# A change to a kernel

A Trainium2 kernel in Tile. Each change is traced through the code before it is run; then its result is given, and at the end why.

## The inputs

From the reference program:

~~~python
D_MODEL = 1024
BATCH = 1
SEQ = 512
DEPTH = 1
CTX_LEN = 256
GRID_W = 64
NORM_EPS = 1e-6
RW_HEAD = 64
RW_HEADS = D_MODEL // RW_HEAD
RW_DIM = RW_HEADS * RW_HEAD
RW_DECAY_LORA = 64
RW_AAA_LORA = 64
RW_GATE_LORA = 128
RW_GN_EPS = 64e-5
RW_COLS = 3 * RW_DIM + 2 * RW_DECAY_LORA + 2 * RW_AAA_LORA + RW_GATE_LORA
RW_SPLITS = (RW_DIM, 2 * RW_DIM, 3 * RW_DIM, 3 * RW_DIM + 2 * RW_DECAY_LORA, 3 * RW_DIM + 2 * RW_DECAY_LORA + 2 * RW_AAA_LORA)
SSM_DIM = 2 * D_MODEL
SSM_HEAD = 64
SSM_HEADS = SSM_DIM // SSM_HEAD
SSM_GROUPS = 4
SSM_HPG = SSM_HEADS // SSM_GROUPS
SSM_STATE = 128
SSM_CONV = 5
SSM_CHUNK = 128
SSM_BC = SSM_GROUPS * SSM_STATE
SSM_CONV_DIM = SSM_DIM + 2 * SSM_BC
SSM_COLS = SSM_DIM + SSM_CONV_DIM + 2 * SSM_HEADS
GATE_COLS = 2 * D_MODEL
N_IN = RW_COLS + SSM_COLS + GATE_COLS
IN_SPLITS = (RW_COLS, RW_COLS + SSM_COLS)
N_EXPERTS = 16
EXPERT_FF = 1024
EC_CAPACITY = 2
F32 = jnp.float32
kernel_name = 'hybrid_rwkv7_mamba2_ec_moe_dit_block'
~~~

The reference program's inputs, by name, type and shape:

~~~text
x: float32 [1, 512, 1024]
c: float32 [1, 1024]
ctx: float32 [1, 256, 1024]
c_ctx: float32 [1024]
ada_w: float32 [1, 1024, 6144]
ada_b: float32 [1, 6144]
norm1_pre: float32 [1, 1024]
norm1_post: float32 [1, 1024]
norm2_pre: float32 [1, 1024]
norm2_post: float32 [1, 1024]
w_in: float32 [1, 1024, 10688]
rw_mu: float32 [1, 2, 3456]
rw_w0: float32 [1, 2, 1024]
rw_w2: float32 [1, 2, 64, 1024]
rw_a0: float32 [1, 2, 1024]
rw_a2: float32 [1, 2, 64, 1024]
rw_g2: float32 [1, 128, 1024]
rw_kk: float32 [1, 1024]
rw_ka: float32 [1, 1024]
rw_rk: float32 [1, 16, 64]
rw_ln_w: float32 [1, 1024]
rw_ln_b: float32 [1, 1024]
ssm_conv_w: float32 [1, 3072, 5]
ssm_conv_b: float32 [1, 3072]
ssm_dt_bias: float32 [1, 2, 32]
ssm_a_log: float32 [1, 2, 32]
ssm_d: float32 [1, 32]
ssm_norm: float32 [1, 2048]
proj_a: float32 [1, 1024, 1024]
proj_b: float32 [1, 2048, 1024]
w_out: float32 [1, 1024, 1024]
router: float32 [1, 1024, 16]
exp_w1: float32 [1, 16, 1024, 1024]
exp_w3: float32 [1, 16, 1024, 1024]
exp_w2: float32 [1, 16, 1024, 1024]
~~~

## The kernel

This version passes the check below. Parts that the changes do not touch are left out, as marked.

~~~python
import itertools
import math
from contextlib import ExitStack
import concourse.bass as bass
import concourse.tile as tile
from concourse import mybir
F32 = mybir.dt.float32
F32R = mybir.dt.float32r
BF = mybir.dt.bfloat16
I32 = mybir.dt.int32
AF = mybir.ActivationFunctionType
OP = mybir.AluOpType
AX = mybir.AxisListType
# ... lines 14 to 16 left out
SEQ = 512
# ... lines 18 to 44 left out
ST = (0, 0, 2, 2, 2, 2, 2, 2, 1, 1, 0, 0, 0, 0, 0, 0)
# ... lines 46 to 78 left out
class Block:
    def __init__(self, tc, A, out):
        self.tc, self.nc, self.A, self.out = tc, tc.nc, A, out
    def consts(self, ctx):
# ... lines 83 to 85 left out
        self.ident = c.tile([128, 128], F32, name="ident")
# ... lines 87 to 97 left out
    def params(self, stage, ps, tag, g):
# ... lines 99 to 101 left out
        for name, ap in g:
# ... lines 103 to 105 left out
            where.append((name, r, n))
# ... lines 107 to 109 left out
        pt = ps.tile([128, 512], F32, name="pt", tag=tag, bufs=4)
        nc.tensor.transpose(pt[:, :r], stage[:r, :], self.ident[:r, :r])
# ... lines 112 to 128 left out
    def ada_rows(self, pool, psum, condT, g, m, tag, bufs):
        nc, A = self.nc, self.A
        ps = psum.tile([128, 512], F32, name="adaps", tag=tag, bufs=bufs)
        w = A["ada_w"][0]
        wt = []
        def load(kt):
            t = pool.tile([128, 2048], F32, name="adaw", tag="adaw", bufs=8 if g == 0 else 2)
            nc.sync.dma_start(t, w[kt * 128:(kt + 1) * 128, g * 2048:(g + 1) * 2048])
            wt.append(t)
# ... lines 138 to 142 left out
        for kt in range(KT):
            if kt + ahead < KT:
                load(kt + ahead)
            for q in range(4):
                nc.tensor.matmul(ps[32 * q:32 * q + m, :], condT[:, kt, :m], wt[kt][:, q * 512:(q + 1) * 512],
                                 start=(kt == 0), stop=(kt == KT - 1), skip_group_check=True, tile_position=(0, 32 * q))
# ... lines 149 to 152 left out
    def mod_T(self, psum, rows, tag, bufs):
        nc = self.nc
        pt = psum.tile([128, 4, 4, 32], F32, name="modT", tag=tag, bufs=bufs)
        for b in range(4):
            nc.tensor.transpose(pt[:, b].rearrange("p q r -> p (q r)"), rows[:, b * 128:(b + 1) * 128], self.ident)
        return pt
    def phase0(self, hl, hc):
# ... lines 160 to 165 left out
        with tc.tile_pool(name="p0", bufs=1) as p, tc.tile_pool(name="p0p", bufs=1, space=PSUM) as ps:
# ... lines 167 to 170 left out
            for name, src, nt in (("xl", A["x"], 4), ("xc", A["ctx"], 2)):
                for i in range(nt):
                    t = p.tile([128, D], F32, name=f"{name}{i}")
                    nc.scalar.dma_start(t, src[0, i * 128:(i + 1) * 128, :])
                    xn.append(t)
# ... lines 176 to 202 left out
            cut = slice(0, SEQ), slice(SEQ, TOK)
            for kt in range(KT):
                for r, t0, nt, _, _ in both:
                    pt = ps.tile([128, 512], F32, name="hT", tag="hT", bufs=4)
                    for i in range(nt):
                        nc.tensor.transpose(pt[:, i * 128:(i + 1) * 128], xn[t0 + i][:, kt * 128:(kt + 1) * 128], self.ident)
# ... lines 209 to 225 left out
            for kt in range(KT):
                for r, t0, nt, H, L in both:
# ... lines 228 to 230 left out
                    nc.scalar.activation(x, x, AF.Identity, bias=m[1], scale=m[0])
                    (nc.vector if r or kt % 4 == 3 else nc.gpsimd).tensor_sub(L[:, kt, :], x, H[:, kt, :].bitcast(F32))
                if kt == 4:
                    self.first.append(self.load_w(3200, 128))
    def late_params(self, pool, ps):
        A = self.A
        stage = pool.tile([128, 776], F32, name="stage", tag="t1", bufs=2)[:, :128]
        self.finish(self.params(stage, ps, "ra", [
            ("npre2", A["norm2_pre"]), ("w0", A["rw_w0"]), ("a0", A["rw_a0"]), ("kk", A["rw_kk"]), ("ka", A["rw_ka"]),
            ("rk", A["rw_rk"]), ("lnw", A["rw_ln_w"]), ("lnb", A["rw_ln_b"]), ("cb", A["ssm_conv_b"]), ("snorm", A["ssm_norm"])]))
# ... lines 241 to 264 left out
    def inproj_g(self, n, ctx, w):
# ... lines 266 to 269 left out
        for j, (w_, H) in enumerate(((hi, 0), (hi, 1), (lo, 0))):
# ... lines 271 to 279 left out
    def shift(self, dst, off, pl, pc, blk):
# ... lines 281 to 283 left out
        if pc is not None:
            parts.append((dst[:, 0:CTX], pc, CTX))
        for o, ps, n in parts:
# ... lines 287 to 289 left out
    def columns(self, t):
        t = t[:, 0:128].bitcast(I32)
        self.nc.gpsimd.iota(t, pattern=[[1, 128]], base=0, channel_multiplier=-1)
        return t
    def masks(self):
        nc, c = self.nc, self.c
        with self.tc.tile_pool(name="mk", bufs=1) as m:
            jp = self.columns(m.tile([128, 128], F32, name="jp"))
            nc.vector.tensor_scalar(self.ident, jp, 0.0, None, op0=OP.is_equal)
            si = m.tile([128, 128], I32, name="si")
# ... lines 300 to 302 left out
            nc.vector.tensor_copy(df, jp[:, 0:64])
# ... lines 304 to 307 left out
            nc.vector.tensor_scalar(mk[:, 0, 0], df, 0.0, None, op0=OP.is_gt)
            nc.vector.tensor_scalar(mk[:, 0, 1], df, 0.0, None, op0=OP.is_ge)
            nc.vector.tensor_scalar(mk[0:64, 1, 0], sf[0:64], 63.0, None, op0=OP.is_gt)
# ... lines 311 to 317 left out
    def setup1(self, pool, tp):
# ... lines 319 to 326 left out
        for i, n in enumerate(("w0", "a0")):
            nc.vector.tensor_scalar(self.wa[:, i], P[n][:, 0:16], 0.5, None, op0=OP.mult)
        nc.vector.memset(self.half, 0.5)
        self.pcs, self.PC = (self.const(192).rearrange("p (b d s) -> p b d s", d=2, s=12) for _ in range(2))
# ... lines 331 to 341 left out
    def zeros(self, pool):
        self.zb = pool.tile([128, 512], BF, name="zb")
        self.nc.vector.memset(self.zb, 0.0)
    def setup_conv(self, pool, tags):
        self.us, self.ctags = [], tags[1:]
        for i in range(2):
            u = pool.tile([128, 776], F32, name=f"u{i}", tag=tags[0], bufs=2)
            self.nc.gpsimd.memset(u, 0.0)
            self.us.append(u)
# ... lines 351 to 367 left out
    def low_in(self, pool, i, x, y):
        nc = self.nc
        H = [slice(0, 64), slice(64, 128)]
# ... lines 371 to 387 left out
    def conv(self, pool, b, w):
# ... lines 389 to 400 left out
        nc.scalar.activation(acc[:, s:s + n], u[:, s:s + n], AF.Identity, bias=P["cb"][:, b:b + 1], scale=cw[:, b, 0:1])
# ... lines 402 to 411 left out
    def zgate(self, pool, b, w, tag="zg", bufs=1):
        nc = self.nc
        z = b < 16
        pl, _ = yield from self.inproj_g(128, False, w)
# ... lines 416 to 425 left out
    def filler(self, pool, blocks):
# ... lines 427 to 442 left out
        for i, k in enumerate(blocks):
# ... lines 444 to 459 left out
    def rw_in(self, pool, z):
# ... lines 461 to 467 left out
        for j, (x, p) in enumerate(blocks):
# ... lines 469 to 471 left out
            else:
# ... lines 473 to 475 left out
                t.append(tile(TOK if x else SEQ, {8: "k", 16: "v", 0: "r"}[x]))
                self.shift(t[-1], CTX if x else 0, pl, pc, x + p)
                if x == 0:
                    self.kvr.append(t)
# ... lines 480 to 518 left out
        return ps.tile([128, SEQ], F32, name="ra", tag="ra"), ps.tile([128, CTX], F32, name="rac", tag="ra")
    def rw_head(self, pool, ps, p, f):
# ... lines 521 to 524 left out
        H = [slice(0, 64), slice(64, 128)]
        for i, n in enumerate(("rw_w2", "rw_a2")):
# ... lines 527 to 531 left out
        for d, h in enumerate(H):
# ... lines 533 to 537 left out
        for i0, n in ((0, 4), (4, 2)):
            pt = ps.tile([128, 4, 128], F32, name="pvt", tag="ra")
            for i in range(n):
                nc.tensor.transpose(pt[:, i], v[:, (i0 + i) * 128:(i0 + i + 1) * 128], self.ident)
# ... lines 542 to 554 left out
        nc.scalar.activation(rn, rn, AF.Ln)
        nc.scalar.activation(rn, rn, AF.Exp, scale=-0.5)
# ... lines 557 to 559 left out
    def rw_elem(self, pool, ps, p, d, f):
# ... lines 561 to 566 left out
        def low(i, bias):
            o = tile(TOK, "sa"[i], 1 + i)
            h = slice(64 * d, 64 * d + 64)
            pl, pc = self.two(ps)
            x = self.low[i, d]
            for q, c in ((pl, slice(CTX, TOK)), (pc, slice(0, CTX))):
# ... lines 573 to 575 left out
            nc.scalar.activation(o[:, CTX:], pl, AF.Tanh, bias=bias, scale=0.5)
            nc.scalar.activation(o[:, :CTX], pc, AF.Tanh, bias=bias, scale=0.5)
            if HE[i]:
                nc.scalar.activation(o, o, AF.Identity, bias=self.half, scale=0.5)
# ... lines 580 to 588 left out
        E = pool.tile([128, 12, 65], F32, name="E", tag="E", bufs=1)
        one, now, prev, end = ((slice(0, 1), slice(1, 65), slice(0, 64), 64) if d == 0 else
                               (slice(64, 65), slice(0, 64), slice(1, 65), 0))
        nc.gpsimd.memset(E[:, :, one], 1.0)
        nc.scalar.activation(E[:, :, now], ch(s), AF.Exp, scale=-C0)
        IE = tile(TOK, "IE")
        nc.scalar.activation(IE, s, AF.Exp, scale=C0)
        AR = self.tp.tile([128, 20, 64], F32, name="AR", tag="AR", bufs=2)
        if d == 0:
            nc.gpsimd.tensor_copy(self.pcs[:, p, d, :], E[:, :, end])
            nc.vector.tensor_mul(AR[:, 0:12], ch(nkk), E[:, :, prev])
            nc.vector.tensor_mul(AR[:, 12:20], ch(r), E[:, 4:12, now])
        else:
            nc.gpsimd.tensor_copy(self.pcs[:, p, d, 0:4], E[:, 3::-1, end])
            nc.gpsimd.tensor_copy(self.pcs[:, p, d, 4:12], E[:, 11:3:-1, end])
            nc.vector.tensor_mul(AR[:, 3::-1, ::-1], ch(nkk)[:, 0:4], E[:, 0:4, prev])
            nc.vector.tensor_mul(AR[:, 11:3:-1, ::-1], ch(nkk)[:, 4:12], E[:, 4:12, prev])
            nc.vector.tensor_mul(AR[:, 19:11:-1], ch(r), E[:, 4:12, now])
# ... lines 607 to 611 left out
        nc.scalar.activation(a, a, AF.Identity, scale=P["ka"][:, p:p + 1], bias=self.ka1[:, p:p + 1])
# ... lines 613 to 629 left out
    def rw_products(self, pool, ps, p, d, AR, BK, f, t2, last=False):
        nc = self.nc
        H = [slice(0, 64), slice(64, 128)]
# ... lines 633 to 639 left out
        Xs = [pool.tile([128, 20, 64], F32, name="X", tag="X", bufs=2) for _ in range(2)]
        for u0, m in ((0, 1), (4, 2), (8, 2)):
            pa = [ps.tile([128, 4, m, 64], F32, name="pab", tag="ra") for _ in range(2)]
# ... lines 643 to 650 left out
            for a, X in enumerate(Xs):
                o = X[:, 4:20].rearrange("p (x u) t -> p u x t", x=2)[:, u0 - 4:u0] if m > 1 else X[:, 0:4, None]
                nc.vector.tensor_mul(o, pa[a], self.mk[:, d, None, 0:m].to_broadcast([128, 4, m, 64]))
            f()
            f()
        for a, X in enumerate(Xs):
            xs = X.rearrange("q (g u) t -> q g (u t)", u=2)
            for b in range(2):
                q = 2 * d + b
                nc.sync.dma_start(self.d1[p % 3][:, 24 * q + 12 * a:24 * q + 12 * a + 12, :],
                                  X[32 * q:32 * q + 32, 0:12, 32 * b:32 * b + 32])
            nc.sync.dma_start(self.d3[p % 3][d, :, 12 * a:12 * a + 12], X[64 * d:64 * d + 32, 0:12, 32:64])
            nc.sync.dma_start(ALd[:, V[d], d, a].rearrange("g k t -> k g t"), xs[V[d], 0:6])
            nc.sync.dma_start(RBd[:, :, d, a].rearrange("g k t -> k g t"), xs[:, 6:10])
# ... lines 665 to 667 left out
        for g in range(3):
            pt = ps.tile([128, 4, 128], F32, name="pbt", tag="ra")
            for u in range(4):
                nc.tensor.transpose(pt[:, u], BK[:, chunk(4 * g + u)].rearrange("p x t -> p (x t)"), self.ident)
# ... lines 672 to 677 left out
    def tri(self, pool, p):
# ... lines 679 to 682 left out
        lo, hi = slice(0, 16), slice(16, 32)
        for i, (x, y) in enumerate(((lo, lo), (hi, hi), (lo, hi))):
            nc.sync.dma_start(Ad[:, i], d1[x, :, y].rearrange("s u t -> u s t"))
        prod = lambda n: pool.tile([96, 512], F32, name="pr", tag="pr", bufs=PRB)[:, :n]
        for s in range(14, -1, -1):
            n, r = 15 - s, slice(s + 1, 16)
            prv = prod(2 * n * n).rearrange("p (h c t) -> p h c t", h=2, t=n)
            nc.vector.tensor_mul(prv, T[:, :, r, r], Ad[:, 0:2, s, r][:, :, None, :].to_broadcast([96, 2, n, n]))
            nc.vector.reduce_sum(T[:, :, r, s], prv, axis=AX.X)
# ... lines 692 to 699 left out
        for c in range(0, 16, 2):
            n = c + 2
            prv = prod(32 * n).rearrange("p (c s t) -> p c s t", c=2, s=16)
            nc.vector.tensor_mul(prv, T[:, 1, c:c + 2, 0:n][:, :, None, :].to_broadcast([96, 2, 16, n]),
                                 Ad[:, 2, :, 0:n][:, None].to_broadcast([96, 2, 16, n]))
            nc.vector.reduce_sum(W[:, c:c + 2], prv, axis=AX.X)
            if c % 4:
                yield
        for s in range(0, 16, 2):
            n = 16 - s
            prv = prod(32 * n).rearrange("p (c s x) -> p c s x", c=16, s=2)
            nc.vector.tensor_mul(prv, W[:, :, s:16][:, :, None, :].to_broadcast([96, 16, 2, n]),
                                 U[:, s:s + 2, s:16][:, None].to_broadcast([96, 16, 2, n]))
            nc.vector.reduce_sum(Tf[:, 16:32, s:s + 2], prv, axis=AX.X)
# ... lines 714 to 718 left out
    def tri2(self, pool, ps, tag, p):
# ... lines 720 to 732 left out
        for _ in range(LAG if tag == "A" else 1):
            yield
        Xs = A21
        lo, hi = [[slice(64 * d + x, 64 * d + x + 32) for d in range(2)] for x in (0, 32)]
# ... lines 737 to 746 left out
        for u0 in (0, 12):
            px = ps.tile([128, 12, 32], F32, name="py", tag=tag)
# ... lines 749 to 768 left out
    def scan_load(self, t, p, g):
        nc = self.nc
        q = nc.scalar if p + g == 0 else nc.sync
        H = [slice(0, 64), slice(64, 128)]
# ... lines 773 to 792 left out
    def scan(self, pool, ps, p, side):
        nc = self.nc
        H = [slice(0, 64), slice(64, 128)]
# ... lines 796 to 798 left out
        mm = lambda o, w, x, f=True, l=True: nc.tensor.matmul(o, w, x, start=f, stop=l, skip_group_check=True)
# ... lines 800 to 802 left out
        for s in range(12):
# ... lines 804 to 810 left out
            if s == 3:
                for h in range(2):
                    y.append(ps.tile([128, 2, 256], F32, name=f"py{h}", tag="y", bufs=2))
                    mm(y[h].rearrange("p r t -> p (r t)"), self.zb[:, :128], self.zb)
# ... lines 815 to 827 left out
            if s < 11:
                pn = ctile()
                for d in range(2):
                    mm(pn[H[d]], self.ident[H[d], H[d]], SV[H[d], :, d, j], True, False)
# ... lines 832 to 843 left out
            if s < 11:
                for r, a, d in every:
                    mm(pn[H[d], r, a], BT[:, r, d, j, a], SV[:, r, d, j, a], False, True)
                for d in range(2):
                    o = SV[H[d], :, d, j + 1] if j < 1 else nxt[0][H[d], :, d, 0]
                    nc.vector.tensor_mul(o, pn[H[d]], self.PC[H[d], 2 * p:2 * p + 2, :, s:s + 1].to_broadcast([64, 2, 2, 64]))
# ... lines 850 to 852 left out
            for _ in range(SS if p == 0 else 1):
# ... lines 854 to 856 left out
    def rw_out(self, pool, ps, pp, py):
# ... lines 858 to 862 left out
        for h in range(2):
            nc.scalar.activation(ys[:, h], py[h], AF.Copy)
        yield
        for r in range(2):
            p, y = 2 * pp + r, ys[:, :, r]
            bon = tile("obon")
            nc.sync.dma_start(bon, self.bond[p])
            lg = pool.tile([128, 128], F32, name="lg", tag="lg", bufs=1)
            nc.sync.dma_start(lg, self.A["rw_g2"][0][:, p * 128:(p + 1) * 128])
            yield
            pm = psum()
            nc.tensor.matmul(half(pm), self.bones, y, start=True, stop=True)
            dv = tile("od")
            nc.vector.scalar_tensor_tensor(half(dv), half(pm), -1.0 / 64, y, op0=OP.mult, op1=OP.add)
            nc.scalar.activation(y, half(dv), AF.Square)
            yield
            pv = psum()
            nc.tensor.matmul(half(pv), self.bones, y, start=True, stop=True)
            sd = tile("osd")
            nc.scalar.activation(sd, pv, AF.Ln, bias=self.gneps, scale=1.0 / 64)
            nc.scalar.activation(sd, sd, AF.Exp, scale=-0.5)
            nc.vector.tensor_mul(dv, dv, sd)
            nc.scalar.activation(dv, dv, AF.Identity, bias=P["lnb"][:, p:p + 1], scale=P["lnw"][:, p:p + 1])
            nc.gpsimd.tensor_add(dv, dv, bon)
            yield
            pg = psum()
            nc.tensor.matmul(pg, lg, self.xg, start=True, stop=True)
            nc.vector.tensor_mul(dv, dv, pg)
            hl = pool.tile([128, 2, SEQ], F32R, name="ohl", tag="ohl", bufs=1)
            nc.scalar.activation(hl[:, 0], dv, AF.Copy)
            nc.vector.tensor_sub(hl[:, 1], dv, hl[:, 0].bitcast(F32))
            nc.gpsimd.dma_start(self.yad[p], hl.bitcast(F32))
# ... lines 895 to 910 stand in the diff
            nc.gpsimd.dma_start(self.dpar[64 * h:64 * h + 64, :],
                                bass.AP(tensor=A["ssm_d"].tensor, offset=A["ssm_d"].offset + h, ap=[[0, 64], [2, 16]]))
        self.CH = sp.tile([128, SEQ], F32R, name="CH")
        self.ecumT = sp.tile([128, 4, 64], F32, name="ecumT")
        self.dtT = sp.tile([128, 4, 64], F32, name="dtT")
        self.sfT = sp.tile([128, 6, 64], F32, name="sfT")
        self.dec = sp.tile([128, 4, 64], F32, name="dec")
        T = lambda n: p.tile([64, TOK], F32, name=n)
        x, u, w, s2, q = (T(f"dt{i}") for i in range(5))
        nc.sync.dma_start(x, self.dtd)
        prm = p.tile([64, 2], F32, name="dtprm")
        nc.sync.dma_start(prm[:, 0:1], A["ssm_dt_bias"][0].rearrange("d h -> (d h)")[:, None])
        nc.sync.dma_start(prm[:, 1:2], A["ssm_a_log"][0].rearrange("d h -> (d h)")[:, None])
        na = p.tile([64, 1], F32, name="dtna")
        nc.scalar.activation(na, prm[:, 1:2], AF.Exp)
        nc.vector.tensor_scalar(na, na, -1.0, None, op0=OP.mult)
        nc.vector.tensor_scalar(x, x, prm[:, 0:1], None, op0=OP.add)
        nc.scalar.activation(u, x, AF.Abs)
        nc.scalar.activation(u, u, AF.Exp, scale=-1.0)
        nc.vector.tensor_scalar(w, u, 2.0, None, op0=OP.add)
        nc.vector.reciprocal(w, w)
        nc.vector.tensor_mul(u, u, w)
        nc.vector.tensor_mul(s2, u, u)
        nc.vector.tensor_scalar(q, s2, 2.0 / 17, 2.0 / 15, op0=OP.mult, op1=OP.add)
        for k in (13, 11, 9, 7, 5, 3, 1):
            nc.vector.tensor_mul(q, q, s2)
            nc.vector.tensor_scalar(q, q, 2.0 / k, None, op0=OP.add)
        nc.vector.tensor_mul(q, q, u)
        dt = q
# ... lines 940 to 946 left out
        hf, hb = slice(0, 32), slice(32, 64)
        L, C = slice(CTX, TOK), slice(0, CTX)
        def scan(o, h, t, back):
            r = slice(None, None, -1) if back else slice(None)
            nc.vector.tensor_tensor_scan(o[h, t][:, r], m128[h, t], da[h, t][:, r], 0.0, OP.mult, OP.add)
        scan(cum, hf, L, False)
        scan(cum, hb, L, True)
        scan(opp, hf, L, True)
        scan(opp, hb, L, False)
        scan(opp, hf, C, True)
        scan(opp, hb, C, False)
        nc.vector.tensor_sub(opp, opp, da)
        nc.scalar.activation(opp, opp, AF.Exp)
        nc.vector.tensor_mul(opp, opp, dt)
        nc.vector.tensor_copy(self.CH[0:64], cum[:, L])
        nc.vector.tensor_sub(self.CH[64:128], cum[:, L], self.CH[0:64].bitcast(F32))
        end = p.tile([64, 4], F32, name="dtend")
        cc = cum[:, L].rearrange("p (c t) -> p c t", t=128)
        nc.vector.tensor_copy(end[hf], cc[hf, :, 127])
        nc.vector.tensor_copy(end[hb], cc[hb, :, 0])
        yield
        tile = lambda n: ps.tile([128, n, 64], F32, name="dtp", tag="A", bufs=1)
        pt = tile(4)
        for c in range(4):
            nc.tensor.transpose(pt[:, c], cum[:, CTX + 128 * c:CTX + 128 * c + 128], self.ident[0:64, 0:64])
        nc.scalar.activation(self.ecumT, pt, AF.Exp)
        nc.vector.tensor_scalar(self.ncumT, pt, -1.0, None, op0=OP.mult)
        yield
        pt = tile(4)
# ... lines 976 to 981 stand in the diff
            nc.tensor.transpose(pt[:, c], opp[:, 128 * c:128 * c + 128], self.ident[0:64, 0:64])
        nc.vector.tensor_copy(self.sfT, pt)
        yield
        pt = tile(4)
        for c in range(4):
            nc.tensor.matmul(pt[:, c], end[:, c:c + 1].to_broadcast([64, 128]), self.ident[0:64, 0:64], start=True, stop=True)
        nc.scalar.activation(self.dec, pt, AF.Exp)
    hd = staticmethod(lambda t: t.rearrange("p (e v) -> p e v", v=64))
    def per_head(self, t, i, d, g):
        return t[:, i, d * 32 + 8 * g:d * 32 + 8 * g + 8][:, :, None].to_broadcast([128, 8, 64])
    def ssd_prep(self, pool, ps, g):
        nc, hd = self.nc, self.hd
        any_ps = lambda: ps.tile([128, 512], F32, name="sps", tag="sps", bufs=2)
        Bc = pool.tile([128, TOK], F32, name="Bc", tag="Bc", bufs=1)
        nc.sync.dma_start(Bc, self.xd[16 + g])
        Cc = pool.tile([128, SEQ], F32, name="Cc", tag="Cc", bufs=1)
        nc.sync.dma_start(Cc, self.xd[20 + g][:, CTX:])
        xc = pool.tile([128, 4, TOK], F32, name="xc", tag="xc", bufs=1)
        for b in range(4):
            nc.sync.dma_start(xc[:, b], self.xd[4 * g + b])
        xt = pool.tile([128, 6, 512], F32, name="xt", tag="xt", bufs=2)
        Bt = pool.tile([128, 6, 128], F32, name="Bt", tag="Bt", bufs=1)
# ... lines 1004 to 1009 stand in the diff
            for i in range(n):
                nc.tensor.transpose(pt[:, i * 128:i * 128 + 128], Bc[:, (i0 + i) * 128:(i0 + i) * 128 + 128], self.ident)
            nc.scalar.activation(Bt[:, i0:i0 + n].rearrange("p i n -> p (i n)"), pt[:, :n * 128], AF.Copy)
            yield 512 * n
        for i in range(6):
            pt = any_ps()
            for b in range(4):
                nc.tensor.transpose(pt[:, b * 128:b * 128 + 128], xc[:, b, i * 128:i * 128 + 128], self.ident)
            nc.scalar.activation(xt[:, i], pt, AF.Copy)
            yield 2048
        pt = any_ps()
        for c in range(4):
# ... lines 1022 to 1027 stand in the diff
            hs = pool.tile([128, 4, 512], F32, name="hs", tag="hs", bufs=1)
            xss = []
            scaled = lambda i: self.ssd_scaled(pool, xt, i, d, g)
            xss = [scaled(0), scaled(1)]
            pt = any_ps()
            for i in range(2):
                nc.tensor.matmul(pt, Bt[:, i], xss[i], start=i == 0, stop=i == 1)
                xss.append(scaled(2 + cs[i]))
                yield 2048
            nc.scalar.activation(hs[:, cs[0]], pt, AF.Copy)
            for k in range(3):
                c, cn = cs[k], cs[k + 1]
                pt = any_ps()
                nc.tensor.matmul(pt, Bt[:, 2 + c], xss[2 + k], start=True, stop=True)
                if k == 0:
                    xss.append(scaled(2 + cs[2]))
                nc.gpsimd.tensor_mul(hd(hs[:, cn]), hd(hs[:, c]), self.per_head(self.dec, c, d, g))
                nc.vector.tensor_add(hs[:, cn], hs[:, cn], pt)
                yield 2048
            for k in range(4):
                c = cs[k]
                pt = any_ps()
                nc.tensor.matmul(pt, Cc[:, c * 128:c * 128 + 128], hs[:, c], start=True, stop=True)
                if d == 0:
                    nc.vector.tensor_mul(hd(yi[:, c]), hd(pt), self.per_head(self.ecumT, c, d, g))
                else:
# ... lines 1054 to 1059 stand in the diff
        self.nc.vector.tensor_mul(self.hd(xs), self.hd(xt[:, i]), self.per_head(self.sfT, i, d, g))
        return xs
# ... lines 1062 to 1113 stand in the diff
        while gen is not None and cols > 0:
            n = next(gen, None)
            if n is None:
                return
            cols -= n
            self.feed(n * self.mix)
    def ssd_out(self, pool, B, py, z, xk):
        nc, P = self.nc, self.P
        y = pool.tile([128, SEQ], F32, name="y2", tag="y2", bufs=2)
        nc.vector.scalar_tensor_tensor(y, xk, self.dpar[:, B:B + 1], py.rearrange("p c t -> p (c t)"), op0=OP.mult, op1=OP.add)
        nc.gpsimd.tensor_mul(y, y, z)
        if B == 0:
            nc.scalar.activation(self.sqs, y, AF.Square)
        else:
            sq = pool.tile([128, SEQ], F32, name="y2s", tag="y2s", bufs=1)
            nc.scalar.activation(sq, y, AF.Square)
            nc.gpsimd.tensor_add(self.sqs, self.sqs, sq)
        w = pool.tile([128, SEQ], F32, name="y2w", tag="y2w", bufs=1)
        nc.vector.tensor_scalar(w.rearrange("p (r c) -> p c r", r=ROWS), y.rearrange("p (c r) -> p c r", r=ROWS),
                                P["snorm"][:, B:B + 1], None, op0=OP.mult)
        hl = pool.tile([128, 2, SEQ], F32R, name="yhl", tag="yhl", bufs=1)
        nc.scalar.activation(hl[:, 0], w, AF.Copy)
        nc.vector.tensor_sub(hl[:, 1], w, hl[:, 0].bitcast(F32))
        nc.sync.dma_start(self.ybd[B], hl.bitcast(F32))
    def ssd_norm(self, pool, ps):
        nc = self.nc
        self.rsb = self.sqs
        tile = lambda: ps.tile([128, 512], F32, name="pss", tag="sps", bufs=2)
        pss = tile()
# ... lines 1143 to 1148 left out
        for i in range(4):
            nc.tensor.matmul(pss[:, i * 128:i * 128 + 128], rs[:, i:i + 1].to_broadcast([128, 128]), self.ident, start=True, stop=True)
        nc.vector.tensor_copy(self.rsb.rearrange("p (r c) -> p c r", r=ROWS), pss.rearrange("p (c r) -> p c r", r=ROWS))
    def load_ya(self, pool):
        ya = []
        for tag, n, bufs in (("xc", 3, 1), ("hs", 2, 1), ("xt", 3, 2)):
# ... lines 1155 to 1160 left out
    def project_a(self, ob, g, w):
# ... lines 1162 to 1164 left out
        for j, (x, h) in enumerate(((0, 0), (0, 1), (1, 0))):
# ... lines 1166 to 1170 left out
    def merge(self, hl, pool, ps):
# ... lines 1172 to 1190 left out
        wo = [hl.tile([128, KT, 512], F32R, name=f"wo{i}", tag=t) for i, t in enumerate(("hlH", "hlL"))]
        self.wo = [wo, self.wq]
        Wo = A["w_out"][0].rearrange("(k p) n -> p k n", p=128)
        def load_o(j):
            h, k = divmod(j, 4)
            ks = slice(2 * k, 2 * k + 2)
# ... lines 1197 to 1237 left out
    def merge_out(self, hl, pool, ps):
# ... lines 1239 to 1243 left out
        xn = [tile(D, "xn", 2) for _ in range(2)]
        H = [slice(0, 512), slice(512, 1024)]
        def project(i, ks, hs=(0, 1)):
            mH, mL = (self.mHL[:, i, j] for j in range(2))
            if po[i] is None:
                po[i] = [ps.tile([128, 512], F32, name="wo", tag="mp", bufs=5) for _ in range(2)]
# ... lines 1250 to 1256 left out
        def squares(xs):
            ss = tile(2, "oss", 4)
            for h in range(2):
                nc.scalar.activation(xn[1][:, 0:512], xs[h], AF.Square, accum_out=ss[:, h:h + 1])
            return ss
        def rsqrt2(dst, ss):
            v, y = tile(1, "rv", 2), tile(1, "ry", 2)
            nc.vector.tensor_scalar(ss[:, 0:1], ss[:, 0:1], ss[:, 1:2], 1.0 / D, op0=OP.add, op1=OP.mult)
            nc.scalar.activation(y, ss[:, 0:1], AF.Sqrt, bias=self.eps)
# ... lines 1266 to 1271 left out
        def residual(i):
            ss = squares(po[i])
            pg[i] = [tile(512, "pg", 2) for _ in range(2)]
# ... lines 1275 to 1283 left out
        def turn(i, s=iter(())):
            hT[i] = pool.tile([128, KT, 128], F32, name="hT2", tag="hT2", bufs=2)
            for h in range(2):
                p = ps.tile([128, 4, 128], F32, name="xT", tag="xT", bufs=2)
                for q in range(4):
                    nc.tensor.transpose(p[:, q], self.x1[:, i, h * 512 + q * 128:h * 512 + q * 128 + 128], self.ident)
# ... lines 1290 to 1331 left out
        for k in range(KT):
            nc.tensor.matmul(pl[:, 4], self.mod2[:, 1, k:k + 1].to_broadcast([128, 128]), rt[:, 1, k], start=k == 0, stop=k == KT - 1)
# ... lines 1334 to 1348 left out
        nc.scalar.activation(m[:, 4:5], self.eps, AF.Exp)
        b = lambda t: t[:, :, None].to_broadcast([128, 4, 16])
        nc.vector.reduce_max(m[:, 0:4], aff, axis=AX.X)
        nc.vector.tensor_sub(aff, aff, b(m[:, 0:4]))
        nc.scalar.activation(aff, aff, AF.Exp)
        nc.vector.reduce_sum(m[:, 4:8], aff, axis=AX.X)
# ... lines 1355 to 1358 left out
        for i in range(4):
            if i > 1:
                xn.append(tile(D, "xn", 2))
# ... lines 1362 to 1364 left out
    def warm(self, ps, tag, bufs, n):
        if n:
            t = ps.tile([128, 512], F32, name="warm", tag=tag, bufs=bufs)
            for _ in range(n):
                self.nc.tensor.matmul(t[:, 0:128], self.ident, self.ident, start=True, stop=True)
    def ada_late(self, pool, gi):
# ... lines 1371 to 1381 left out
        for q in range(2):
            pr = slice(32 * (gq + q), 32 * (gq + q) + 1)
            cs = slice(q * 512, q * 512 + 512)
            e = [pool.tile([128, 512], F32, name="aext", tag="aext", bufs=2) for _ in range(2)]
            nc.sync.dma_start(e[0][pr, :512], A["ada_b"][:, gc + q * 512:gc + q * 512 + 512])
            nc.sync.dma_start(e[1][pr, :512], A[post][:, cs])
            nc.vector.tensor_add(e[0][pr, :512], e[0][pr, :512], rows[pr])
            nc.vector.tensor_mul(e[0][pr, :512], e[0][pr, :512], e[1][pr, :512])
            nc.sync.dma_start(self.Gd[gi:gi + 1, cs], e[0][pr, :512])
        if gi == 1:
            nc.vector.scalar_tensor_tensor(self.mod2[:, 0], self.mod2[:, 0], 1.0, P["npre2"], op0=OP.add, op1=OP.mult)
    def w_src(self, i):
        e, j = divmod(i, 12)
        q = j // 2
        name, ks, fs = "exp_w2", slice(2 * j - 16, 2 * j - 14), slice(0, D)
        if j < 8:
            name, ks = ("exp_w1", "exp_w3")[j % 2], slice(2 * q, 2 * q + 2)
            if e == 15:
                ks, fs = slice(4 * (q % 2), 4 * (q % 2) + 4), slice(512 * (q // 2), 512 * (q // 2) + 512)
# ... lines 1401 to 1406 left out
    def w_load(self, i, ts, pin=False):
# ... lines 1408 to 1413 left out
        for j, t in enumerate(ts):
            pin(self.nc.sync.dma_start(t.rearrange("p a (b f) -> p (a b) f", b=k // 2), src[:, n * j:n * j + n]))
        return [ts[0][:, 0], ts[-1][:, ts[-1].shape[1] - 1]]
    def route_in(self, rp, pool):
# ... lines 1418 to 1424 left out
        nc.vector.scalar_tensor_tensor(self.rt[:, 0], self.rt[:, 1], -.5, self.mod2[:, 0, :, None].to_broadcast([128, KT, 16]),
                                       op0=OP.mult, op1=OP.mult)
        self.G1 = pool.tile([128, D], F32, name="G1", tag="G1")
        nc.sync.dma_start(self.G1, self.Gd[0:1, :].to_broadcast([128, D]))
        for i in range(4):
            nc.sync.dma_start(self.x1[:, i], A["x"][0, i * 128:i * 128 + 128, :])
    def route(self, pool, op, ps):
        nc = self.nc
        pa = ps.tile([16, SEQ], F32, name="paf", tag="paf", bufs=1)
        for i in range(4):
            nc.tensor.transpose(pa[:, i * 128:i * 128 + 128], self.aff[:, i], self.ident)
# ... lines 1436 to 1438 left out
        upto, all_, sel = (t[:, 0, 128 * j:128 * j + 64].bitcast(BF) for j in range(3))
        sel = sel[:, 0:64].rearrange("p (i e) -> p i e", e=16)
        nc.vector.tensor_scalar(upto, self.columns(t[:, 1, 256:384]), 0.0, None, op0=OP.is_ge)
# ... lines 1442 to 1446 left out
        pt = ps.tile([128, 4, 16], F32, name="pps", tag="plg", bufs=1)
        for i in range(4):
            nc.tensor.transpose(pt[:, i], w[8][:, i * 128:i * 128 + 128], self.ident[0:16, 0:16])
        nc.vector.tensor_scalar(sel, pt, 0.0, None, op0=OP.is_lt)
        pp = ps.tile([128, 4, 16], F32, name="pos", tag="paf", bufs=1)
        for i in range(4):
            for j in range(i + 1):
                nc.tensor.matmul(pp[:, i], upto if j == i else all_, sel[:, j], start=j == 0, stop=j == i)
        rt = self.rp.tile([128, 2, KT, 16], F32R, name="rt2", tag="rt").rearrange("p j k e -> p (j k e)")
        posT = rt[:, 0:64].rearrange("p (i e) -> p i e", e=16)
        nc.vector.tensor_mul(posT, pp, sel)
# ... lines 1458 to 1465 left out
    def one_hot(self, o, e):
        n = list(o.shape)
        self.nc.vector.tensor_tensor(o, e[..., None].to_broadcast(n), self.slot[:, None, None, :].to_broadcast(n), op=OP.is_equal)
    def gather(self, ps, tags, h):
# ... lines 1470 to 1478 left out
        for kt in range(KT):
# ... lines 1480 to 1484 left out
            nc.scalar.activation(self.xe[h][:, kt].rearrange("p e s -> p (e s)"), pt, AF.Identity,
                                 bias=self.mod2[:, 1, kt:kt + 1], scale=self.mod2[:, 0, kt:kt + 1])
            yield
    def experts(self, slots, hl, rp, pool, ps):
# ... lines 1489 to 1507 left out
        ph, hid, hd, yf, O, Y, OH = {}, {}, {}, {}, {}, {}, {}
        def front(e, g=iter(()), fill=iter(()), steps=8 * (1,)):
            ph[e] = [ps.tile([128, 512], F32, name="ph", tag="ph", bufs=2) for _ in range(2)]
            for k in range(4):
                w1, w3 = take(12 * e + 2 * k), take(12 * e + 2 * k + 1)
                for j in range(2):
                    next(g, None)
                    kt = 2 * k + j
                    x = self.xe[e // 4][:, kt, e % 4]
                    for f in range(2):
                        fs = slice(512 * f, 512 * f + 512)
                        nc.tensor.matmul(ph[e][f][0:64], x, w1[j][:, fs], start=kt == 0, stop=kt == 7, skip_group_check=True)
                        nc.tensor.matmul(ph[e][f][64:128], x, w3[j][:, fs], start=kt == 0, stop=kt == 7, skip_group_check=True)
                    for _ in range(steps[kt]):
                        next(fill, None)
            self.finish(fill)
            hid[e] = [hx[:, f] for f in range(2)]
            for f in range(2):
                nc.scalar.activation(hid[e][f], ph[e][f], AF.Copy)
        def front_last(fill, steps):
            e = 15
            ph[e] = [ps.tile([128, 512], F32, name="ph", tag="ph", bufs=2) for _ in range(2)]
            hid[e] = []
            for f in range(2):
                for q in range(2):
# ... lines 1533 to 1536 left out
                    for j in range(4):
                        kt = 4 * q + j
                        x, cs = self.xe[3][:, kt, 3], slice(512 * (j % 2), 512 * (j % 2) + 512)
                        nc.tensor.matmul(ph[e][f][0:64], x, w1[j // 2][:, cs], start=kt == 0, stop=kt == 7, skip_group_check=True)
                        nc.tensor.matmul(ph[e][f][64:128], x, w3[j // 2][:, cs], start=kt == 0, stop=kt == 7, skip_group_check=True)
                        for _ in range(steps[8 * f + kt]):
# ... lines 1543 to 1546 left out
                hid[e].append(hx[:, f])
                nc.scalar.activation(hid[e][f], ph[e][f], AF.Copy)
            for _ in fill:
                pass
            py = back(e)
            next(py)
# ... lines 1553 to 1555 left out
            next(py)
            gates(e)
            return self.finish(py)
        def twice(e):
            if e not in OH:
                o2 = OH[e] = self.op.tile([128, 4, 2, 64], F32R, name="o2", tag="o2", bufs=1)
                self.one_hot(o2, self.posT[:, :, e:e + 1].to_broadcast([128, 4, 2]))
            return OH.pop(e).rearrange("p i a s -> p i (a s)")
        def by_slot(e, o2):
            po = ps.tile([128, 512], F32, name="poh", tag="pt", bufs=2)
            for i in range(4):
                nc.tensor.transpose(po[:, i * 128:i * 128 + 128], o2[:, i].bitcast(F32), self.ident)
            O[e] = self.ys[:, 4 + e % 4]
            nc.scalar.activation(O[e], po, AF.Copy)
        def hidden(e, f):
            if not f:
                hd[e] = hx[:, 2].rearrange("p (k s) -> p k s", s=64)
            pt = ps.tile([128, 4, 128], F32, name="pht", tag="pt", bufs=2)
            for b in range(4):
                nc.tensor.transpose(pt[:, b], hid[e][f][:, b * 128:b * 128 + 128], self.ident)
# ... lines 1576 to 1578 left out
            nc.vector.tensor_mul(hd[e][:, 4 * f:4 * f + 4], sg, pt[:, :, 64:128])
        def gates(e):
# ... lines 1581 to 1584 left out
            nc.vector.reduce_sum(self.gate[:, e:e + 1], pg, axis=AX.X)
            if 3 < e < 15:
                by_slot(e, o2)
        def back(e):
            py = ps.tile([128, 512], F32, name="pye", tag="py", bufs=2)
            for k in range(4):
                w2 = take(12 * e + 8 + k)
                for j in range(2):
                    kt = 2 * k + j
                    for c in range(2):
                        nc.tensor.matmul(py[64 * c:64 * c + 64], hd[e][:, kt], w2[j][:, 512 * c:512 * c + 512],
                                         start=kt == 0, stop=kt == 7, skip_group_check=True)
                yield
            if e == 15:
                return py
            yf[e] = yfs.rearrange("p a (b f) -> p (a b) f", b=2)[:, e % 4]
            nc.scalar.activation(yf[e], py, AF.Copy, scale=self.gate[:, e:e + 1])
            if e > 6:
                split(e)
        def split(e):
            Y[e] = [self.ys[:, 2 * (e % 2) + h] for h in range(2)]
            for h, y in enumerate(Y[e]):
                own, other = slice(64 * h, 64 * h + 64), slice(64 - 64 * h, 128 - 64 * h)
                nc.scalar.activation(y[own], yf[e][own], AF.Copy)
                nc.vector.tensor_sub(y[other], yf[e][own], y[own].bitcast(F32))
        def scatter(grp):
            for i in range(4):
                for h in range(2):
                    pc = ps.tile([128, 512], F32, name="psc", tag="psc", bufs=2)
                    for k, e in enumerate(grp):
# ... lines 1615 to 1621 left out
        def tokens(dst, src, o2):
            pt = ps.tile([128, 512], F32, name="tok", tag="py", bufs=2)
            for i in range(4):
                for h in range(2):
                    nc.tensor.matmul(pt[64 * h:64 * h + 64], o2[:, i, 64 * h:64 * h + 64].bitcast(F32), src[:, i, 512 * h:512 * h + 512],
                                     start=i == 0, stop=i == 3, skip_group_check=True)
# ... lines 1628 to 1635 left out
        def inv_rms(dst, src):
            n = src.shape[1]
            y, v, w = (fin2[:, 1, 140 + 4 * j:140 + 4 * j + n] for j in range(3))
            nc.scalar.activation(y, src, AF.Sqrt, scale=1.0 / D, bias=self.eps)
# ... lines 1640 to 1655 left out
        def rows(r):
            for i in r:
                for c in range(2):
                    cs = slice(512 * c, 512 * c + 512)
                    a = self.acc[:, i, cs]
                    nc.vector.scalar_tensor_tensor(a, a, fin2[:, 1, 172 + i:173 + i], G[:, cs], op0=OP.mult, op1=OP.mult)
                    (nc.gpsimd if c or i < 3 else nc.vector).tensor_add(a, a, self.x1[:, i, cs])
# ... lines 1663 to 1666 left out
        for e in range(16):
# ... lines 1668 to 1678 left out
            elif e == 13:
                fin = self.op.tile([128, 4, 512], F32, name="fin", tag="xe0")
                fin2 = self.op.tile([128, 4, 512], F32, name="fin", tag="xe1")
                idx = fin2[:, 1, 176:177].bitcast(I32)
                G = fin2[:, 2:4].rearrange("p a f -> p (a f)")
                nc.gpsimd.dma_start(G, self.Gd[1:2, :].to_broadcast([128, D]))
                Gh, pairs, row, half = fin[:, 0], fin2[:, 1, 0:128], fin2[:, 1, 128:132], fin2[:, 1, 132:133]
                for h in range(2):
                    nc.gpsimd.dma_start(Gh[64 * h:64 * h + 64], self.Gd[1:2, 512 * h:512 * h + 512].to_broadcast([64, 512]))
                for h in range(2):
                    nc.vector.tensor_add(pairs[:, 64 * h:64 * h + 64], self.ident[:, 0:64], self.ident[:, 64:128])
# ... lines 1690 to 1696 left out
            elif e == 15:
# ... lines 1698 to 1701 left out
                with self.tc.manual_schedule(engines=set(ML)):
                    py = front_last(fill, ST)
                break
            front(e, g, fill, steps)
            for f in range(3):
                for _ in range(GB[f]):
# ... lines 1708 to 1720 left out
            self.finish(back(e))
        (x, a, y), g = (fin[:, i] for i in (1, 2, 3)), fin2[:, 0]
        ss, rs = fin2[:, 1, 133:134], fin2[:, 1, 134:135]
        nc.vector.scalar_tensor_tensor(y, py, self.gate[:, 15:16], a, op0=OP.mult, op1=OP.add)
# ... lines 1725 to 1730 left out
        nc.gpsimd.indirect_dma_start(out=self.out.rearrange("b s (h d) -> (b s h) d", h=2),
                                     out_offset=bass.IndirectOffsetOnAxis(ap=idx[:, :1], axis=0), in_=y, in_offset=None)
def body(tc, A, out):
    with ExitStack() as ctx:
# ... lines 1735 to 1757 left out
        pl = lambda n, **k: tc.tile_pool(name=n, bufs=1, reuse_waits="tile", **k)
# ... lines 1759 to 1762 left out
        with ExitStack() as hx:
            hcx = hx.enter_context(ExitStack())
            hc = hcx.enter_context(pl("hc"))
            E = mybir.EngineType
            with tc.manual_schedule(engines={E.PE, E.Activation, E.SP}):
# ... lines 1768 to 1785 left out
            with pl("ip", space=PSUM) as B.ip, pl("sc") as sc, pl("scp", space=PSUM) as scp, ExitStack() as scx:
# ... lines 1787 to 1791 left out
                with tc.manual_schedule(engines={mybir.EngineType.PE}):
                    for p in range(4):
                        py = B.scan(sc, scp, p, side)
                        if p == 0:
                            for _ in side:
# ... lines 1797 to 1800 left out
                            sp = hx.enter_context(pl("ssdc", side="right"))
                            sc2 = scx.enter_context(pl("sc2"))
                            B.late = itertools.chain(B.ada_late(sc2, 0), B.ada_late(sc2, 1))
                        side = B.rw_out(sc2, scp, p, py)
                        next(side)
                        if p == 1:
                            setup = B.ssd_setup(sp, sc2, scp)
# ... lines 1808 to 1813 left out
                    for _ in range(8):
# ... lines 1815 to 1821 left out
            B.zeros(sp)
# ... lines 1823 to 1846 left out
        with pl("mg") as mg:
# ... lines 1848 to 1856 left out
            with pl("mg2") as m2, pl("mgo", space=PSUM) as mp:
# ... lines 1858 to 1860 left out
                B.early += [B.w_load(2 + ER + i, [t], True) for i, t in enumerate((B.once[:, 0], B.once[:, 1], B.cst, B.hx))]
# ... lines 1862 to 1889 left out
~~~

## The check

Each version is built for the chip and then run in the instruction-level simulator with its race detector on. The run must end, and the outputs must be finite and agree with the reference within bounds. A version can fail by a data race, a semaphore race, a deadlock, NaN or inf, wrong values, a read of memory that it has not written, or a refusal by the build. The simulator fills memory that was never written with NaN and refuses most reads of bytes that still belong to an earlier tile. Tile gives a tile its slot at its first write; tiles of one tag take their slots in the order in which the code first writes them, while other ready work may be reordered; a deadlock over slots is found when the kernel is built. The race detector takes semaphore waits and drains, with what follows from them, as order. Queue order serves between TensorE's matmuls and transposes, except in the row-tile case below; on another engine it does not order a compute instruction's write after an earlier compute instruction's read, whatever the distance. It also counts as data races, when nothing orders them, two engines on one PSUM bank and 32-partition quadrant, reads included; two matmuls from different row tiles of one tiling mode into one bank and quadrant; and two Pool instructions in which different Q7 cores both read or both write the same 16 partitions, the cores being counted from each operand's start partition. A wait on an engine's compute instruction covers its earlier compute instructions. Most reads of SBUF or PSUM bytes last written under another tensor's name are refused, padding included.

## Change 1, to the kernel above

~~~diff
--- before.py
+++ after.py
@@ -895,16 +895,13 @@
     def ssd_setup(self, sp, p, ps):
         nc, A = self.nc, self.A
         self.sp = sp
-        self.identR = sp.tile([128, 128], F32R, name="identR")
-        nc.vector.tensor_copy(self.identR, self.ident)
         sel = self.sel = sp.tile([128, 64], F32R, name="sel")
         nc.vector.tensor_add(sel, self.ident[:, 0:64], self.ident[:, 64:128])
-        self.neg = sp.tile([128, 2, 4, 128], F32R, name="neg")
+        self.fore = sp.tile([128, 4, 128], I32, name="fore")
         self.ncumT = sp.tile([128, 4, 64], F32, name="ncumT")
         jp = self.columns(self.ncumT.rearrange("p c h -> p (c h)"))
-        for d, op in ((0, OP.is_lt), (1, OP.is_gt)):
-            for c in range(4):
-                nc.vector.tensor_scalar(self.neg[:, d, c], jp, 0.0, -30000.0, op0=op, op1=OP.mult)
+        for c in range(4):
+            nc.vector.tensor_scalar(self.fore[:, c], jp, 0.0, None, op0=OP.is_ge)
         nc.vector.memset(self.ones, 1.0)
         self.dpar = sp.tile([128, 16], F32, name="dpar")
         for h in range(2):
@@ -976,6 +973,10 @@
         for c in range(4):
             nc.tensor.transpose(pt[:, c], dt[:, CTX + 128 * c:CTX + 128 * c + 128], self.ident[0:64, 0:64])
         nc.vector.tensor_copy(self.dtT, pt)
+        ln = self.sfT[:, 0:4]
+        nc.vector.tensor_scalar(ln, self.dtT, 1e-37, None, op0=OP.max)
+        nc.scalar.activation(ln, ln, AF.Ln)
+        nc.vector.tensor_add(self.ncumT, self.ncumT, ln)
         yield
         pt = tile(6)
         for c in range(6):
@@ -1004,6 +1005,7 @@
         cb = pool.tile([128, 512], F32, name="cb", tag="cb", bufs=2)
         yi = pool.tile([128, 4, 512], F32, name="yi", tag="yi", bufs=2)
         self.sg[g] = xt, cb, yi
+        cd = pool.tile([128, 4, 9], F32, name="cd", tag="cd", bufs=1)
         yield 0
         for i0, n in ((0, 4), (4, 2)):
             pt = any_ps()
@@ -1022,6 +1024,10 @@
             nc.tensor.matmul(pt[:, c * 128:c * 128 + 128], Bc[:, CTX + c * 128:CTX + c * 128 + 128], Cc[:, c * 128:c * 128 + 128],
                              start=True, stop=True)
         nc.scalar.activation(cb, pt, AF.Copy)
+        t = pool.tile([128, 512], F32, name="xs", tag="xs", bufs=3).rearrange("p (c t) -> p c t", c=4)
+        nc.vector.tensor_mul(t, pt.rearrange("p (c t) -> p c t", c=4), self.ident[:, None].to_broadcast([128, 4, 128]))
+        nc.vector.reduce_sum(cd[:, :, 8], t, axis=AX.X)
+        nc.vector.tensor_mul(cd[:, :, 0:8], cd[:, :, 8:9].to_broadcast([128, 4, 8]), self.dtT[:, :, 32 + 8 * g:40 + 8 * g])
         yield 2048
         for d in range(2):
             cs = [0, 1, 2, 3] if d == 0 else [3, 2, 1, 0]
@@ -1054,6 +1060,9 @@
                     t = pool.tile([128, 512], F32, name="xs", tag="xs", bufs=3)
                     nc.vector.tensor_mul(hd(t), hd(pt), self.per_head(self.ecumT, c, d, g))
                     nc.gpsimd.tensor_add(yi[:, c], yi[:, c], t)
+                    t = pool.tile([128, 512], F32, name="xs", tag="xs", bufs=3)
+                    nc.gpsimd.tensor_mul(hd(t), hd(xt[:, 2 + c]), cd[:, c, 0:8, None].to_broadcast([128, 8, 64]))
+                    nc.gpsimd.tensor_add(yi[:, c], yi[:, c], t)
                 yield 2048
     def ssd_scaled(self, pool, xt, i, d, g):
         xs = pool.tile([128, 512], F32, name="xs", tag="xs", bufs=3)
@@ -1062,52 +1071,48 @@
     def ssd_main(self, pool, ps, g, prep):
         nc, P = self.nc, self.P
         xt, cb, yi = self.sg[g]
-        units = [(b, d) for b in range(4) for d in range(2)]
-        py, ms, tl = {}, {}, {}
-        def front(b, d):
-            if d == 0:
+        units = [(b, i) for b in range(4) for i in range(2)]
+        ms, tl = {}, {}
+        def front(b, i):
+            if i == 0:
                 z = tl[b] = [pool.tile([128, SEQ], F32, name=n, tag=n, bufs=2) for n in ("zt", "xk")]
                 nc.sync.dma_start(z[0], self.zd[4 * g + b])
                 nc.sync.dma_start(z[1], self.xd[4 * g + b][:, CTX:])
-                xdt = tl[b, 0] = []
-                for e in (2 * b, 2 * b + 1):
-                    t = pool.tile([128, 2, 4, 64], F32, name="xdt", tag="xdt", bufs=4)
-                    r = self.dtT.rearrange("p c (d h) -> p d c h", d=2)[:, :, :, 8 * g + e:8 * g + e + 1]
-                    for dd in range(2):
-                        nc.gpsimd.tensor_mul(t[:, dd], xt[:, 2:6, e * 64:e * 64 + 64], r[:, dd].to_broadcast([128, 4, 64]))
-                    xdt.append(t)
-            m = ms[b, d] = []
-            for e in (2 * b, 2 * b + 1):
-                r = d * 32 + 8 * g + e
-                pt = ps.tile([128, 512], F32, name="sel", tag="sel", bufs=2)
-                nc.tensor.matmul(pt, self.sel[:, r:r + 1].to_broadcast([128, 128]), self.CH, start=True, stop=False)
-                nc.tensor.matmul(pt, self.identR, self.neg[:, d].rearrange("p c t -> p (c t)"), start=False, stop=True)
-                M = pool.tile([128, 4, 128], F32, name="M", tag="M", bufs=4)
-                for c in range(4):
-                    nc.scalar.activation(M[:, c], pt[:, c * 128:c * 128 + 128], AF.Exp, bias=self.ncumT[:, c, r:r + 1])
-                nc.vector.tensor_mul(M.rearrange("p c t -> p (c t)"), M.rearrange("p c t -> p (c t)"), cb)
-                m.append(M)
-        def back(b, d):
-            if d == 0:
-                t = py[b] = ps.tile([128, 4, 128], F32, name="sy", tag="sy", bufs=2)
-                nc.tensor.matmul(t.rearrange("p c t -> p (c t)"), self.zb[:, :128], self.zb, start=True, stop=True,
+            pt = [ps.tile([128, 4, 128], F32, name="sel", tag="sel", bufs=2) for _ in range(2)]
+            X = pool.tile([128, 4, 128], F32, name="X", tag="X", bufs=2)
+            for d in range(2):
+                r = d * 32 + 8 * g + 2 * b + i
+                nc.tensor.matmul(pt[d].rearrange("p c t -> p (c t)"), self.sel[:, r:r + 1].to_broadcast([128, 128]), self.CH, start=True, stop=True)
+                if d:
+                    for c in range(4):
+                        nc.scalar.activation(X[:, c], pt[d][:, c], AF.Identity, bias=self.ncumT[:, c, r:r + 1])
+                else:
+                    nc.vector.tensor_add(pt[d], pt[d], self.ncumT[:, :, r:r + 1].to_broadcast([128, 4, 128]))
+            nc.vector.copy_predicated(X, self.fore, pt[0])
+            nc.scalar.activation(pt[0], X, AF.Exp)
+            M = ms[b, i] = pool.tile([128, 4, 128], F32, name="M", tag="M", bufs=4)
+            nc.vector.tensor_mul(M, pt[0], cb.rearrange("p (c t) -> p c t", c=4))
+        def back(b):
+            py = ps.tile([128, 4, 128], F32, name="sy", tag="sy", bufs=2)
+            nc.tensor.matmul(py.rearrange("p c t -> p (c t)"), self.zb[:, :128], self.zb, start=True, stop=True,
+                             skip_group_check=True)
+            for c in range(4):
+                nc.tensor.matmul(py[:, c], yi[:, c, b * 128:b * 128 + 128], self.ident, start=False, stop=False,
                                  skip_group_check=True)
-                for c in range(4):
-                    nc.tensor.matmul(t[:, c], yi[:, c, b * 128:b * 128 + 128], self.ident, start=False, stop=False,
-                                     skip_group_check=True)
             for c in range(4):
                 for i in range(2):
-                    nc.tensor.matmul(py[b][64 * i:64 * i + 64, c], tl[b, 0][i][:, d, c], ms[b, d][i][:, c], start=False,
+                    h = 128 * b + 64 * i
+                    nc.tensor.matmul(py[64 * i:64 * i + 64, c], xt[:, 2 + c, h:h + 64], ms[b, i][:, c], start=False,
                                      stop=False, skip_group_check=True)
-            if d == 1:
-                self.ssd_out(pool, 4 * g + b, py[b], *tl[b])
+            self.ssd_out(pool, 4 * g + b, py, *tl[b])
         front(*units[0])
-        for i, u in enumerate(units):
-            if i + 1 < len(units):
-                front(*units[i + 1])
+        for n, (b, i) in enumerate(units):
+            if n + 1 < len(units):
+                front(*units[n + 1])
             self.weave(prep, self.prepc)
             self.feed(self.hop)
-            back(*u)
+            if i:
+                back(b)
         if prep is not None:
             self.weave(prep, 1 << 30)
     def weave(self, gen, cols):
~~~

### Trace

**Step 1. Hunks in order.**
- `ssd_setup`: `identR` [128,128] F32R and `neg` [128,2,4,128] F32R go. `fore` [128,4,128] I32 comes, filled by four `is_ge` writes from `jp`.
- `ssd_setup` after `dtT`: `ln` = `self.sfT[:, 0:4]` gets max, Ln, and is added to `ncumT`.
- `ssd_prep`: new tile `cd` [128,4,9], tag `cd`, bufs 1.
- `ssd_prep` after `cb`: one more `xs` tile, a diagonal product, a reduce into `cd[:, :, 8]`, a product into `cd[:, :, 0:8]`.
- `ssd_prep`, d=1: a second `xs` tile, two Pool instructions, the product into `t` and the add into `yi[:, c]`.
- `ssd_main`: units become (b, i); `xdt` goes; `X` bufs 2 is new; two `sel` PSUM tiles per front; `back(b)` once per b.

**Step 2. The mask and its bytes.** `columns` writes `iota(pattern=[[1, 128]], base=0, channel_multiplier=-1)`, so `jp[s, t] = t - s`. It lives in the first 128 words of `ncumT`. `ncumT` is written again only by `tensor_scalar(self.ncumT, pt, -1.0, ...)`, after a yield, on the same named tile, so Tile sees write after read. `fore[:, c]` covers c = 0..3, all 512 columns, with 1 where t >= s. Every byte of `fore` is written before a predicated copy.

**Step 3. Does the algebra hold?** The old code summed d=0 over t >= s and d=1 over t <= s, since `neg` masked `is_lt` for d=0 and `is_gt` for d=1. The diagonal was therefore counted for both. The new M takes the d=0 exponent where t >= s and the d=1 exponent where t < s, so the d=1 diagonal is missing: cb[t,t] · dt_1[t] · x[t], the exponent being 0 there.
The `cd` hunk supplies it. `t` = pt · ident, summed over the last axis, gives cb[t,t] per chunk at partition t. It is multiplied by `dtT[:, :, 32 + 8g : 40 + 8g]`, the eight d=1 heads of group g. For g=0 these are columns 32..39; for g=3, 56..63, inside 64. The Pool product with `xt[:, 2 + c]` uses token partitions and (head, 64) columns, the layout of `yi[:, c]`. Chunk index 2+c skips the two context chunks, as the old `xt[:, 2:6]` did. The term closes the gap exactly.

**Step 4. The dt factor.** `xdt` carried dt_d[s]. Now `ncumT` = -cum_s + ln dt_s, per row r = 32d + 8g + 2b + i, so exp gives the decay times dt_s. For b=0, i=0, g=0: r = 0 and 32; for b=3, i=1, g=3: r = 31 and 63. Both agree with the old `d * 32 + 8 * g + e`, where e = 2b+i. The diagonal d=0 term gets dt_0 through the same route, which matches.

**Step 5. Can NaN or inf arise?** Ln of dt = 0 would give -inf, but `OP.max` with 1e-37 stands before it. Could a nonselected branch overflow? The d=0 exponent for t < s may be large and positive, yet the selection happens on exponents: `copy_predicated(X, self.fore, pt[0])` precedes `activation(pt[0], X, AF.Exp)`. Selected exponents are decays plus ln dt. No inf times 0 occurs, and no exp of a discarded side is taken.

**Step 6. `sfT` as scratch.** `ln` is written by VectorE, transformed by ScalarE in place, read by the add, and later overwritten by `tensor_copy(self.sfT, pt)` over all six chunks. Same tile and name; its final readers in `ssd_scaled` see the copy. `dtT` is written just above by `tensor_copy(self.dtT, pt)`, the first read following it.

**Step 7. Operand legality.** `tensor_add(pt[d], pt[d], ncumT...)` has one PSUM input and an fp32 PSUM output. `copy_predicated` has `pt[0]` in PSUM, with mask and destination in SBUF, all starting at partition 0. The exp writes fp32 to PSUM by ScalarE. The PSUM page of the Trainium skill allows 4-byte writes there from both engines and at most one PSUM tensor input to VectorE; all three comply. The Pool instructions touch `t`, `xt`, `cd`, `yi`, all SBUF. The mask is a 4-byte integer; the Trainium skill states no dtype rule for the mask, so a small doubt remains there. Shapes are [128,4,128] throughout, and `cd[:, c, 0:8, None]` is [128,8,1], broadcast to [128,8,64].

**Step 8. PSUM engines.** `pt[0]` sees PE, VectorE add, VectorE copy, ScalarE exp, VectorE mul: a data chain, each link on bytes the last one wrote. `pt[1]` sees PE, then four ScalarE reads. The two tiles sit in separate slots. In prep, `pt` is read by ScalarE into `cb` and by VectorE for the diagonal: two readers on one bank with no data edge. Tile serialises two engines on one bank within one tensor, so that pair is ordered.

**Step 9. Slots of `sel`.** Unit 0 takes both slots; unit 1's first matmul waits for the four ScalarE reads, the second for unit 0's `tensor_mul(M, ...)`. Those need `ncumT`, `X`, `cb` and an M slot, none of which depends on a later PE instruction. M: at n=1, `front(1,0)` makes the third M before `back(0)` frees two. The fifth M, for (2,0) at n=3, reuses (0,0)'s slot, freed by `back(0)` at n=1, earlier in PE order. The last unit n=7 issues no front, then `back(3)`. No cycle.

**Step 10. Slots of `X`, `xs`, `zt`, `cd`.** `X` is freed by the exp of its own unit. `zt`/`xk`: b+1 loads before `back(b)`, two live, two slots. For `xs`: the diagonal tile is freed by the reduce; `scaled(0)`, `scaled(1)`, `scaled(2+cs[0])` use three; the fourth waits on matmul i=0, issued earlier. In the d=1 tail each trip takes two tiles, freed by Pool adds, with older `xss` consumed by matmuls above. `cd` with one slot: g+1's reduce waits on g's four Pool products, already issued. None waits on something later.

**Step 11. Accumulation.** `py` gets one zero matmul with `start=True`, four adds of `yi`, then eight of `xt` by M with `start=False`; nothing restarts the bank. Columns h = 128b + 64i: last 448..511, inside 512. Outputs on partitions 64i; contraction is 128 rows everywhere, so no two row tiles meet. `sel` and `CH` still contract 128 partitions.

**Step 12. Space and removed names.** `neg` and `identR` free 4608 bytes against 2048 for `fore`; `xdt` frees 8192 against 4096 for `X` and 144 for `cd`. Growth is negative. No printed line still reads `identR`, `neg` or `xdt`.

**Step 13. Weighing.** No fault was followed to a failure. The riskiest new access is the predicated copy from `pt[0]` into `X`. `X` is wholly written by the four `activation(X[:, c], ...)` lines first, and `pt[0]` by the matmul and add before it. What remains is the builder's taste in masks and unseen pool lines. The forecast is a pass.

Verdict before the run: it passes the check (chance of passing: 83 in 100).

### Result

The version passed the check. It also gave the right result on a Trainium2 chip.

## Why change 1 passed

A near version produced NaN or inf:

~~~text
NonfiniteError: dt.float32@sel_11827_set:[[512, 128], [1, 128]]_acted has 2 nonfinite elements, 0.01220703125%
~~~

From that version to this one:

~~~diff
--- before.py
+++ after.py
@@ -1079,17 +1079,18 @@
                 nc.sync.dma_start(z[0], self.zd[4 * g + b])
                 nc.sync.dma_start(z[1], self.xd[4 * g + b][:, CTX:])
-            E = []
+            pt = [ps.tile([128, 4, 128], F32, name="sel", tag="sel", bufs=2) for _ in range(2)]
+            X = pool.tile([128, 4, 128], F32, name="X", tag="X", bufs=2)
             for d in range(2):
                 r = d * 32 + 8 * g + 2 * b + i
-                pt = ps.tile([128, 512], F32, name="sel", tag="sel", bufs=2)
-                nc.tensor.matmul(pt, self.sel[:, r:r + 1].to_broadcast([128, 128]), self.CH, start=True, stop=True)
-                o = pool.tile([128, 512], F32, name="Eb", tag="Eb", bufs=2) if d else pt
-                for c in range(4):
-                    cs = slice(c * 128, c * 128 + 128)
-                    nc.scalar.activation(o[:, cs], pt[:, cs], AF.Exp, bias=self.ncumT[:, c, r:r + 1])
-                E.append(o)
+                nc.tensor.matmul(pt[d].rearrange("p c t -> p (c t)"), self.sel[:, r:r + 1].to_broadcast([128, 128]), self.CH, start=True, stop=True)
+                if d:
+                    for c in range(4):
+                        nc.scalar.activation(X[:, c], pt[d][:, c], AF.Identity, bias=self.ncumT[:, c, r:r + 1])
+                else:
+                    nc.vector.tensor_add(pt[d], pt[d], self.ncumT[:, :, r:r + 1].to_broadcast([128, 4, 128]))
+            nc.vector.copy_predicated(X, self.fore, pt[0])
+            nc.scalar.activation(pt[0], X, AF.Exp)
             M = ms[b, i] = pool.tile([128, 4, 128], F32, name="M", tag="M", bufs=4)
-            nc.vector.copy_predicated(E[1], self.fore.rearrange("p c t -> p (c t)"), E[0])
-            nc.vector.tensor_mul(M.rearrange("p c t -> p (c t)"), E[1], cb)
+            nc.vector.tensor_mul(M, pt[0], cb.rearrange("p (c t) -> p c t", c=4))
         def back(b):
             py = ps.tile([128, 4, 128], F32, name="sy", tag="sy", bufs=2)
~~~

The place most likely to break is the discarded triangle. For d=0 at t < s, the value in `pt[0]` after adding `ncumT` is cum_t - cum_s + ln dt_s. The decay difference is positive there and can exceed what fp32 exp can hold. The kernel before the change added -30000 through `self.neg` before its exp. This version has no such bias, so it selects first: `copy_predicated(X, self.fore, pt[0])` picks between the d=0 and d=1 exponents, and only then `activation(pt[0], X, AF.Exp)` runs. Every kept exponent is a nonpositive decay plus ln dt, with dt floored at 1e-37 before `AF.Ln`.

The near version exponentiated both directions first and selected afterwards. Its d=0 results went into the `sel` tile itself (`o = ... if d else pt`), one 128-column chunk at a time. The message names a `sel` tile, 128 by 128 with row step 512, with 2 nonfinite elements: 2/16384 is 0.0122%. That matches one d=0 chunk exp. The check stopped at that write, although the later predicated copy would have dropped a discarded element. The message does not give the positions, but this version takes the exp of every kept exponent and passes, so the two elements lie in the discarded triangle. The rule, that an exp's result may not be nonfinite even in an element dropped later, comes from the message.

The trace in hindsight. Step 5 decided it: the selection is on exponents, so "no exp of a discarded side is taken". The near version's message shows that exact hazard.

One false step. Step 2 says `ncumT` "is written again only by `tensor_scalar(self.ncumT, pt, -1.0, ...)`"; the change also writes it with `nc.vector.tensor_add(self.ncumT, self.ncumT, ln)`. Step 4 uses that add, and the verdict is unaffected.

The recounted sizes (4608, 2048, 8192, 4096, 144 bytes) agree with the code. The pass settles step 7's doubt about the I32 mask for this build, and the chip run gave right results with it. Step 13's unseen pool lines held.

To carry over. When an additive mask before an exp is replaced by a select, check that the select acts on the exponents and precedes the exp, since an overflow in a discarded element already fails this check.
